# A change to a kernel

A Trainium2 kernel in raw Bass for eight cores. Each change is traced through the code before it is run; then its result is given, and at the end why.

## The inputs

From the reference program:

~~~python
D_MODEL = 1024
BATCH = 8
SEQ = 2048
DEPTH = 2
MEM_LEN = 256
XA_HEADS = 4
XA_HEAD_DIM = D_MODEL // XA_HEADS
D_FF = 2816
FOURIER_WIDTH = D_MODEL // 2
FOURIER_GROUPS = 4
FOURIER_GC = FOURIER_WIDTH // FOURIER_GROUPS
CONV_WIDTH = D_MODEL // 2
CONV_GROUPS = 4
CONV_GC = CONV_WIDTH // CONV_GROUPS
CONFORMER_K = 31
EVEN_IN = FOURIER_WIDTH + 2 * CONV_WIDTH
EVEN_MIX = FOURIER_WIDTH + CONV_WIDTH
SHORT_WIDTH = D_MODEL
SHORT_K = 3
N_EVEN = (DEPTH + 1) // 2
N_ODD = DEPTH // 2
N_NORMS = 8
EPS = 1e-6
HALF = 0.5
kernel_name = "hybrid_fourier_conformer_shortconv_encoder"
def setup_inputs(seed: int = 0) -> dict:
    key = jax.random.key(seed)
    ks = jax.random.split(key, 24)
    f32 = jnp.float32
    def nrm(k, shape, fan_in):
        return jax.random.normal(k, shape, f32) * (fan_in ** -0.5)
    def gain(k, shape):
        return 1.0 + 0.05 * jax.random.normal(k, shape, f32)
    def bias(k, shape):
        return 0.02 * jax.random.normal(k, shape, f32)
    return {
        "x": jax.random.normal(ks[0], (BATCH, SEQ, D_MODEL), f32),
        "mem": jax.random.normal(ks[1], (BATCH, MEM_LEN, D_MODEL), f32),
        "norm_g": gain(ks[2], (DEPTH, N_NORMS, D_MODEL)),
        "mem_norm_g": gain(ks[3], (DEPTH, D_MODEL)),
        "ffn_w_gate": nrm(ks[4], (DEPTH, 2, D_MODEL, D_FF), D_MODEL),
        "ffn_w_up": nrm(ks[5], (DEPTH, 2, D_MODEL, D_FF), D_MODEL),
        "ffn_w_down": nrm(ks[6], (DEPTH, 2, D_FF, D_MODEL), D_FF),
        "xa_wq": nrm(ks[7], (DEPTH, D_MODEL, D_MODEL), D_MODEL),
        "xa_wkv": nrm(ks[8], (DEPTH, D_MODEL, 2 * D_MODEL), D_MODEL),
        "xa_wo": nrm(ks[9], (DEPTH, D_MODEL, D_MODEL), D_MODEL),
        "ev_w_in": nrm(ks[10], (N_EVEN, D_MODEL, EVEN_IN), D_MODEL),
        "ev_fourier_w": nrm(ks[11], (N_EVEN, FOURIER_GROUPS, FOURIER_GC, FOURIER_GC), FOURIER_GC),
        "ev_dw_w": nrm(ks[12], (N_EVEN, CONFORMER_K, CONV_WIDTH), CONFORMER_K),
        "ev_dw_b": bias(ks[13], (N_EVEN, CONV_WIDTH)),
        "ev_gn_g": gain(ks[14], (N_EVEN, CONV_WIDTH)),
        "ev_gn_b": bias(ks[15], (N_EVEN, CONV_WIDTH)),
        "ev_w_out": nrm(ks[16], (N_EVEN, EVEN_MIX, D_MODEL), EVEN_MIX),
        "od_w_in": nrm(ks[17], (N_ODD, D_MODEL, 3 * SHORT_WIDTH), D_MODEL),
        "od_conv_w": nrm(ks[18], (N_ODD, SHORT_K, SHORT_WIDTH), SHORT_K),
        "od_w_out": nrm(ks[19], (N_ODD, SHORT_WIDTH, D_MODEL), SHORT_WIDTH),
    }
~~~

## The kernel

This version passes the check below. Parts that the changes do not touch are left out, as marked.

~~~python
import numpy as np
import concourse.bass as bass
import concourse.mybir as mybir
from concourse.bass_utils import run_bass_kernel_spmd
F32 = mybir.dt.float32
BF16 = mybir.dt.bfloat16
AF = mybir.ActivationFunctionType
ALU = mybir.AluOpType
AX = mybir.AxisListType
D = 1024
S = 2048
DFF = 2816
# ... lines 13 to 15 left out
TB = 512
# ... lines 17 to 66 left out
def panel_specs():
# ... lines 68 to 70 left out
    for l in range(L):
        for f in range(2):
            for j in range(NJ):
                for nm, gu in (("ffn_w_gate", "g"), ("ffn_w_up", "u")):
                    specs.append((("gu", l, f, j, gu), 1024,
# ... lines 76 to 142 left out
        self.before = before.at if before else {}
    def tick(self, *key):
        self.n += 1
        self.at[key] = self.n
        return 1
# ... lines 148 to 161 left out
class Ring:
# ... lines 163 to 166 left out
        self.before = before.at if before else {}
# ... lines 168 to 175 left out
    def take(self, w, key, sem=None, last=None):
        while self.nxt in self.held:
            self.nxt = (self.nxt + 1) % self.n
        i = self.nxt
        self.nxt = (i + 1) % self.n
        self.free(w, i)
        self.until[i] = (sem, last) if sem is not None else None
        self.at[key] = i
        return i
    def take_pair(self, w, key, sem, last):
        while True:
            p = (self.nxt + 1) // 2 % (self.n // 2)
            self.nxt = (2 * p + 2) % self.n
            if 2 * p not in self.held and 2 * p + 1 not in self.held:
                break
        for i in (2 * p, 2 * p + 1):
            self.free(w, i)
            self.until[i] = (sem, last)
        self.at[key] = p
        return p
    def take_pair_at(self, w, p, key, sem, last):
        for i in (2 * p, 2 * p + 1):
            self.free(w, i)
            self.until[i] = (sem, last)
        self.at[key] = p
        return p
KV_FROM = (0, 2, 6, 10, 16)
def panel_order():
    order = []
    for l in range(L):
        for hf in range(2):
            for j in range(NJ):
                order += [(("gu", l, 0, j, "g"), hf), (("gu", l, 0, j, "u"), hf)]
# ... lines 209 to 226 left out
        for hf in range(2):
            for j in range(NJ):
                order += [(("gu", l, 1, j, "g"), hf), (("gu", l, 1, j, "u"), hf)]
    return order
def build(before=None):
# ... lines 232 to 248 left out
    TS = [sb("ts%d" % i, OFF_X + i * 3072, [3, TB], BF16) for i in range(3)]
# ... lines 250 to 252 left out
    KP1 = [sb("kp1_%d" % i, OFF_X + 21504 + i * 2048, [TB], F32) for i in range(2)]
    KP5 = [sb("kp5_%d" % i, OFF_X + 25600 + i * 2048, [TB], F32) for i in range(2)]
    KU2 = [sb("ku2_%d" % i, OFF_X + 29696 + i * 2048, [TB], F32) for i in range(2)]
    KU3 = [sb("ku3_%d" % i, OFF_X + 33792 + i * 2048, [TB], F32) for i in range(2)]
# ... lines 257 to 259 left out
    SS = [sb("s%d" % i, OFF_S + i * 2048, [TB], F32) for i in range(2)]
# ... lines 261 to 269 left out
    PP = [nc.alloc_psum_tensor("pp%d" % i, [128, 2 * TB], F32) for i in range(4)]
    P = [PP[b // 2][:, (b % 2) * TB:(b % 2 + 1) * TB] for b in range(8)]
# ... lines 272 to 280 left out
    FE = ar("FE", 49152, [4, 4, TB], BF16)
# ... lines 282 to 284 left out
    AB = ar("AB", 98304, [4, 4, TB], BF16)
# ... lines 286 to 292 left out
    FB = [ar("FB%d" % i, 16384 + i * 4096, [4, TB], BF16) for i in range(2)]
# ... lines 294 to 321 left out
    mm = sem("mm")
# ... lines 323 to 328 left out
    gate = sem("gate")
# ... lines 330 to 336 left out
    ca = sem("copy_act")
    cd = sem("copy_dve")
# ... lines 339 to 374 left out
    bank = ring("bank", 8)
# ... lines 376 to 385 left out
    def tbs(tb):
        return slice(tb * TB, (tb + 1) * TB)
    def kk_(kk):
        return slice(kk * 128, (kk + 1) * 128)
    def panel(w, key, tag=0):
        n = where[key, tag]
        w.wait_ge(wsl[n % NSLOT], 16 * (n // NSLOT + 1))
        return SLOTS[n % NSLOT]
# ... lines 394 to 396 left out
    def feed(e, w, upto):
        while fed[0] < min(upto, len(order)):
            n = fed[0]
            if n >= NSLOT:
# ... lines 401 to 405 left out
                if was[0] == "gu":
# ... lines 407 to 448 left out
    def xn_ready(w, u, t0, t1):
        for t in range(t0, t1):
            if u == 0 and t < 8:
                by = cd if head_by_dve(t) else ca
                w.wait_ge(by, by["ht", t])
            elif turned_by_dve(u, t):
                w.wait_ge(xt[t % 4], xt[t % 4]["x", u, t])
            else:
                w.wait_ge(ca, ca["xt", u, t])
    def head_by_dve(t):
        return t in (0, 2)
    def square_sum(e, w, src, col, scale, key):
        s = sring.take(w, ("sq",) + key, sq, key)
# ... lines 462 to 492 left out
    def dve_pre(e, w, u, t):
# ... lines 494 to 499 left out
        i = xring.take(w, ("x", u, t))
        if u == 0 and t < 8:
            xring.until[i] = (mm, ("turn", t))
# ... lines 503 to 531 left out
    def tile_turn_pe(e, w, u, t, fixed):
# ... lines 533 to 535 left out
        if fixed:
            p = bank.take_pair_at(w, TURNS, ("xt", u, t), ca, ("xt", u, t))
        else:
            p = bank.take_pair(w, ("xt", u, t), ca, ("xt", u, t))
# ... lines 540 to 584 left out
            w.wait_ge(xnt, xnt["x", u, NT - 1 if u > 0 else 7])
            sp_gain(e, 1, subs[u + 1][1] * 8 + subs[u + 1][3], gt1, "pre", u + 1)
    def tail_act(e, w, u, n, last):
        if n == 1:
            act_sq_pre(e, w, u, last)
    def tail_pool(e, w, u, n, last):
        if n == 1:
            pool_pre(e, w, u, last)
    def tail_dve(e, w, u, n, last):
        if n == 1:
            dve_pre(e, w, u, last - 1)
        if n == 3:
            dve_pre(e, w, u, last)
    def tail_sp(e, w, u, last):
        sp_turn(e, w, u, last - 1)
        sp_turn(e, w, u, last)
    def chain_act(e, w, u, t, t0, half):
        act_sq_post(e, w, u, t, half)
        if u + 1 < NU and t > t0 and not held_post(u, t):
            act_sq_pre(e, w, u + 1, t - 1)
    def chain_pool(e, w, u, t, t0, half):
        pool_post(e, w, u, t, half)
        if u + 1 < NU and t > t0 and not held_post(u, t):
            pool_pre(e, w, u + 1, t - 1)
    def chain_dve(e, w, u, t, t0):
        if u + 1 < NU and t > t0 + 1:
            dve_pre(e, w, u + 1, t - 2)
        if not held_post(u, t):
            dve_post(e, w, u, t)
    def chain_sp(e, w, u, t, t0):
        if u + 1 < NU and t > t0 + 1:
            sp_turn(e, w, u + 1, t - 2)
        if subs[u][0] == "ffn":
            sp_store(e, w, u, t)
            if t + 4 < NT:
                sp_load(e, w, u, t + 4)
    def lo(hf):
        return slice(32 * hf, 32 * hf + 16)
    def hi(hf):
        return slice(32 * hf + 16, 32 * hf + 32)
    def tg(t):
        return slice(4 * t, 4 * t + 4)
    def part(groups, k0):
        return [XN[:, groups, k0 + k, :] for k in range(4)]
    def sums(sa):
        return [sa[:, :, k, :] for k in range(4)]
    def after_att(u, hf):
        return hf == 0 and u > 0 and subs[u - 1][0] == "att"
    def held_post(u, t):
        return subs[u][0] == "ffn" and (t == 7 or t == NT - 1 and u + 1 < NU and subs[u + 1][0] == "ffn")
    def late_tile(u, hf):
        if hf:
            return (u, 7)
        return (u - 1, NT - 1) if u > 0 else None
    def late_pre(u, hf):
        if after_att(u, hf):
            return range(11, NT)
        if hf:
            return range(6, 8) if u + 1 < NU else range(0)
        return range(NT - 2, NT) if u > 0 else range(0)
    def key_no(u, hf, j):
        return NJ * (2 * ffns.index(u) + hf) + j
    def half_sums_dve(e, w, u, hf):
        if u > 0 and hf == 0 and subs[u - 1][0] == "att":
            for t in range(2, 6):
                w.wait_ge(xs[t], xs[t][u - 1, t])
        xn_ready(w, u, 8 * hf, 8 * hf + 8)
        a11, a12 = XN[:, lo(hf), 0:4, :], XN[:, lo(hf), 4:8, :]
        a21, a22 = XN[:, hi(hf), 0:4, :], XN[:, hi(hf), 4:8, :]
        if hf == 1:
            w.wait_ge(mm, mm["p7", u, 0, NJ - 1])
        elif u > 0 and subs[u - 1][0] == "ffn":
            w.wait_ge(mm, mm["p7", u - 1, 1, NJ - 1])
        e.tensor_tensor(out=SA1[:, :, :, :], in0=a21, in1=a22, op=ALU.add).then_inc(ssum.h, ssum.tick(u, hf, 1))
        w.wait_ge(ssum, ssum[u, hf, 1])
        e.tensor_tensor(out=SA2[:, :, :, :], in0=SA1[:, :, :, :], in1=a11, op=ALU.subtract).then_inc(ssum.h, ssum.tick(u, hf, 2))
        e.tensor_tensor(out=a21, in0=a11, in1=a21, op=ALU.subtract).then_inc(ssum.h, ssum.tick(u, hf, 3))
        w.wait_ge(ssum, ssum[u, hf, 2])
        e.tensor_tensor(out=SA4[:, :, :, :], in0=a12, in1=SA2[:, :, :, :], op=ALU.subtract).then_inc(ssum.h, ssum.tick(u, hf, 4))
    def turn_pe(e, w, t):
# ... lines 665 to 671 stand in the diff
    def turned(p):
        return PP[p][:, :].rearrange("p (k a r) -> p k a r", k=8, a=4)
    def turn_act(e, w, t):
        w.wait_ge(mm, mm["turn", t])
        e.activation(out=xn_tile(t), in_=turned(bank["turn", t]), func=AF.Copy).then_inc(ca.h, ca.tick("ht", t))
    def turn_dve(e, w, t):
        w.wait_ge(mm, mm["turn", t])
        e.tensor_copy(out=xn_tile(t), in_=turned(bank["turn", t])).then_inc(cd.h, cd.tick("ht", t))
    def tile_sums_dve(e, w, t):
        def key(n):
            return (0, 0, n) if t == 7 else (0, 0, n, t)
        xn_ready(w, 0, t - 4, t - 3)
        xn_ready(w, 0, t, t + 1)
        a11, a12 = XN[:, tg(t - 4), 0:4, :], XN[:, tg(t - 4), 4:8, :]
        a21, a22 = XN[:, tg(t), 0:4, :], XN[:, tg(t), 4:8, :]
        s1, s2, s4 = SA1[:, tg(t - 4), :, :], SA2[:, tg(t - 4), :, :], SA4[:, tg(t - 4), :, :]
        e.tensor_tensor(out=s1, in0=a21, in1=a22, op=ALU.add).then_inc(ssum.h, ssum.tick(*key(1)))
        w.wait_ge(ssum, ssum[key(1)])
        e.tensor_tensor(out=s2, in0=s1, in1=a11, op=ALU.subtract).then_inc(ssum.h, ssum.tick(*key(2)))
        e.tensor_tensor(out=a21, in0=a11, in1=a21, op=ALU.subtract).then_inc(ssum.h, ssum.tick(*key(3)))
        w.wait_ge(ssum, ssum[key(2)])
        e.tensor_tensor(out=s4, in0=a12, in1=s2, op=ALU.subtract).then_inc(ssum.h, ssum.tick(*key(4)))
    def head_tiles(u, t):
        return (6 + 2 * t, 7 + 2 * t) if u == 0 and 1 <= t <= 4 else ()
    def ring_free(w, u, hf, j):
        n = key_no(u, hf, j)
        if n >= 3:
            v, h, jp = ffns[(n - 3) // (2 * NJ)], (n - 3) // NJ % 2, (n - 3) % NJ
            w.wait_ge(mm, mm["p4", v, h, jp])
        if hf == 0 and j < 3 and u > 0 and subs[u - 1][0] == "att":
            w.wait_ge(xs[j], xs[j][u - 1, j])
            w.wait_ge(xnt, xnt["x", u, 2])
    def col_sums_dve(e, w, u, hf, j):
        l, f = subs[u][1], subs[u][2]
        g, up = panel(w, ("gu", l, f, j, "g"), hf), panel(w, ("gu", l, f, j, "u"), hf)
        ts = TS[key_no(u, hf, j) % 3]
        ring_free(w, u, hf, j)
        e.tensor_tensor(out=ts[:, 2, :], in0=up[:, TB:2 * TB], in1=up[:, 0:TB], op=ALU.subtract).then_inc(tsum_a.h, tsum_a.tick(u, hf, j, 3))
        w.wait_ge(tsum_a, tsum_a[u, hf, j, 3])
        e.tensor_tensor(out=ts[:, 1, :], in0=ts[:, 2, :], in1=g[:, 0:TB], op=ALU.add).then_inc(tsum_a.h, tsum_a.tick(u, hf, j, 2))
        e.tensor_tensor(out=up[:, 0:TB], in0=up[:, 0:TB], in1=g[:, 0:TB], op=ALU.subtract).then_inc(tsum_b.h, tsum_b.tick(u, hf, j, 1))
        w.wait_ge(tsum_a, tsum_a[u, hf, j, 2])
        e.tensor_tensor(out=ts[:, 0, :], in0=g[:, TB:2 * TB], in1=ts[:, 1, :], op=ALU.subtract).then_inc(tsum_b.h, tsum_b.tick(u, hf, j, 4))
    def quarter(e, b, wt, mov, start):
        for k in range(4):
            ins = e.matmul(P[b], lhsT=wt[:, kk_(k)], rhs=mov[k], start=start and k == 0, stop=k == 3, skip_group_check=not start)
        return ins
    def p4_pe(e, w, u, hf, j):
        w.wait_ge(tsum_b, tsum_b[u, hf, j, 4])
        w.wait_ge(keep, keep["u3", u, hf, j])
# ... lines 722 to 741 stand in the diff
                quarter(e, b, ts[:, 1, :], sums(SA2), False).then_inc(mm.h, mm.tick("p6", u, hf, j))
                w.wait_ge(ssum, ssum[u, hf, 4])
                w.wait_ge(keep, keep["p5", u, hf, j])
                quarter(e, c, up[:, TB:2 * TB], sums(SA4), False).then_inc(mm.h, mm.tick("p3", u, hf, j))
                give(("gu", l, f, j, "g"), hf, "p3", u, hf, j)
                give(("gu", l, f, j, "u"), hf, "p3", u, hf, j)
                if j:
                    p4_pe(e, w, u, hf, j - 1)
                w.wait_ge(keep, keep["u2", u, hf, j])
                quarter(e, b, ts[:, 2, :], part(hi(hf), 0), False).then_inc(mm.h, mm.tick("p7", u, hf, j))
            for t in range(8 * hf, 8 * hf + 8):
                p = bank.take_pair(w, ("out", u, t), xres, (u, t))
                for nb in range(2):
                    for j in range(NJ):
                        w.wait_ge(prod, prod[u, j, t // 4])
                        w.wait_ge(wd[j], wd[j][u])
                        ins = e.matmul(P[2 * p + nb], lhsT=H[:, j, tr(t % 8)], rhs=WD[:, j, tbs(nb)], start=j == 0, stop=j == NJ - 1)
                    ins.then_inc(mm.h, mm.tick("out", u, t, nb))
                    if t == 8 * hf and nb == 0:
                        p4_pe(e, w, u, hf, NJ - 1)
                for h in head_tiles(u, t - 1):
                    tile_turn_pe(e, w, 0, h, False)
    def keep_act(e, w, name, dst, b, u, hf, j):
        w.wait_ge(mm, mm[{"p1": "p1", "p5": "p5", "u2": "p6", "u3": "p7"}[name], u, hf, j])
        e.activation(out=dst[:, :], in_=P[b], func=AF.Copy).then_inc(keep.h, keep.tick(name, u, hf, j))
    def silu_act(e, w, u, hf, j, second):
        tb = 2 * hf + second
        if second:
            w.wait_ge(mm, mm["p4", u, hf, j])
        else:
            w.wait_ge(comb, comb["c11", u, hf, j])
        s = sring.take(w, ("g", u, j, tb), prod, (u, j, tb))
        e.activation(out=SS[s][:, :], in_=P[bank["b" if second else "a", u, hf, j]], func=AF.Silu).then_inc(gate.h, gate.tick(u, j, tb))
    def ffn_act(e, w, u):
        if u > 0 and subs[u - 1][0] == "att":
            for t in range(5, 10):
                w.wait_ge(xs[t], xs[t][u - 1, t])
        for hf in range(2):
            for j in range(NJ):
                if j == 0 and after_att(u, hf):
                    act_sq_post(e, w, u - 1, NT - 1, False)
                    w.wait_ge(xnt, xnt["x", u, 9])
                if j in (1, 3) and late_pre(u, hf):
                    act_sq_pre(e, w, u + hf, late_pre(u, hf)[-2 if j == 1 else -1])
                if j >= 2:
                    w.wait_ge(comb, comb["c11", u, hf, j - 2])
                    w.wait_ge(comb, comb["c22", u, hf, j - 2])
                    w.wait_ge(comb, comb["c12", u, hf, j - 2])
                if u == 0 and hf == 1 and j == 0:
                    w.wait_ge(xnt, xnt["x", 0, NT - 1])
                b, c = bank["b", u, hf, j], bank["c", u, hf, j]
                keep_act(e, w, "p1", KP1[j % 2], b, u, hf, j)
                keep_act(e, w, "p5", KP5[j % 2], c, u, hf, j)
                keep_act(e, w, "u2", KU2[j % 2], b, u, hf, j)
                silu_act(e, w, u, hf, j, 0)
                if j:
                    silu_act(e, w, u, hf, j - 1, 1)
                if j >= 2:
                    w.wait_ge(prod, prod[u, j - 2, 2 * hf + 1])
                keep_act(e, w, "u3", KU3[j % 2], b, u, hf, j)
            silu_act(e, w, u, hf, NJ - 1, 1)
            for t in range(8 * hf, 8 * hf + 8):
                chain_act(e, w, u, t, 8 * hf, True)
                for h in head_tiles(u, t - 1):
                    tile_turn_act(e, w, 0, h)
                for h in head_tiles(u, t):
                    act_sq_pre(e, w, 0, h)
    def down_rows(j):
        return range(j - 1 + (j >= 9) + (j >= 15), j + (j >= 8) + (j >= 14)) if j < NJ - 1 else ()
    def ffn_pool(e, w, u, l, f):
        for hf in range(2):
            for j in range(NJ):
                if j == 0 and after_att(u, hf):
                    pool_post(e, w, u - 1, NT - 1, False)
                if hf == 0 and j:
                    if u > 0:
                        w.wait_ge(mm, mm["out", u - 1, NT - 1, 1])
                    for c in down_rows(j):
                        rows(e, ("row", "ffn_w_down", (l, f), c), WD[:, c, :], wd[c], (u,))
                freed(e, w, 2)
# ... lines 822 to 831 left out
    def h1_dve(e, w, u, hf, j):
        tb = 2 * hf + 1
        w.wait_ge(gate, gate[u, j, tb])
# ... lines 835 to 837 left out
    def ffn_dve(e, w, u):
        for hf in range(2):
            for j in range(NJ):
# ... lines 841 to 845 left out
                w.wait_ge(mm, mm["p2", u, hf, j])
                w.wait_ge(keep, keep["p1", u, hf, j])
# ... lines 848 to 855 left out
                w.wait_ge(gate, gate[u, j, 2 * hf])
# ... lines 857 to 883 left out
        for hf in range(2):
# ... lines 885 to 918 left out
    def norm_dve(e, w, l, mt):
        w.wait_ge(rstd, rstd["m", l, mt])
        w.wait_ge(mg, mg[l])
        i = xring.take(w, ("m", l, mt))
# ... lines 923 to 925 left out
    def norm_pe(e, w, l, mt):
        i = xring["m", l, mt]
        w.wait_ge(xnt, xnt["m", l, mt])
        p = bank.take_pair(w, ("mt", l, mt), ca, ("mt", l, mt))
# ... lines 930 to 936 left out
    def kv_pe(e, w, l, c):
        wt = panel(w, ("lin", "xa_wkv", l, c))
        for mt in range(2):
            w.wait_ge(ca, ca["mt", l, mt])
        b = bank.take(w, ("kv", l, c), ca, ("kv", l, c))
# ... lines 942 to 947 left out
    def scores_pe(e, w, l, h, part_):
        wt = [panel(w, ("wqt", l, 2 * h + dc)) for dc in range(2)]
        w.wait_ge(ca, ca["kv", l, 2 * h + 1])
        p = bank.take_pair_at(w, TURNS, ("aw", l, h, part_), ca, ("aw", l, h, part_))
# ... lines 952 to 965 left out
    def values_pe(e, w, l, h, mt):
        wt = [panel(w, ("row", "xa_wo", l, 2 * h + dc)) for dc in range(2)]
        w.wait_ge(ca, ca["kv", l, 8 + 2 * h + 1])
        p = bank.take_pair_at(w, TURNS, ("vw", l, h, mt), ca, ("vw", l, h, mt))
# ... lines 970 to 1009 left out
    def glu_pe(e, w, u, k, tb):
        wg = panel(w, ("lin", "ev_w_in", 0, 8 + k))
        wv = panel(w, ("lin", "ev_w_in", 0, 4 + k))
        xn_ready(w, u, 4 * tb, 4 * tb + 4)
        b = bank.take(w, ("g", u, k, tb), gate, (u, k, tb))
        group(e, P[b], [(wg[:, kk_(kk)], XN[:, 16 * tb:16 * tb + 16, kk, :]) for kk in range(8)]).then_inc(mm.h, mm.tick("g", u, k, tb))
        b = bank.take(w, ("u", u, k, tb), prod, (u, k, tb))
# ... lines 1017 to 1020 left out
    def glu_act(e, w, u, k, tb):
        w.wait_ge(mm, mm["g", u, k, tb])
        s = sring.take(w, ("g", u, k, tb), prod, (u, k, tb))
        e.activation(out=SS[s][:, :], in_=P[bank["g", u, k, tb]], func=AF.Sigmoid).then_inc(gate.h, gate.tick(u, k, tb))
    def glu_dve(e, w, u, k, tb):
        w.wait_ge(gate, gate[u, k, tb])
# ... lines 1027 to 1030 left out
        e.tensor_tensor(out=CC[:, 16 + tb * TB:16 + (tb + 1) * TB], in0=P[bank["u", u, k, tb]], in1=SS[s][:, :],
# ... lines 1032 to 1039 left out
    def spread_dve(e, w, k, h):
        pnl = panel(w, ("tz", k, h))
# ... lines 1042 to 1048 left out
    def fin_pe(e, w, g, tb):
        wt = panel(w, ("lin", "ev_w_in", 0, g))
        b = bank.take(w, ("uf", g, tb), ca, ("uf", g, tb))
# ... lines 1052 to 1059 left out
    def conv_pe(e, w, i, kb):
        w.wait_ge(blk, blk[i, 1])
        w.wait_ge(spread, spread[i, kb // 2])
        b = bank.take(w, ("cv", i, kb), ca if kb % 2 == 0 else cd, ("cv", i, kb))
# ... lines 1064 to 1074 left out
    def conv_dve(e, w, i, kb):
# ... lines 1076 to 1078 left out
        e.tensor_copy(out=YT[:, kb, :, :].rearrange("p b c -> p c b"), in_=P[bank["cv", i, kb]].rearrange("p (c b) -> p c b", c=8)
                      ).then_inc(cd.h, cd.tick("cv", i, kb))
    def back_dve(e, w, i):
        w.wait_ge(ca, ca["cv", i, 2])
        w.wait_ge(cd, cd["cv", i, 3])
# ... lines 1084 to 1096 left out
    def centre_pe(e, w, i):
        w.wait_ge(ones, ones["mean"])
        w.wait_ge(convb, convb[i])
        for tb in range(4):
            b = bank.take(w, ("mu", i, tb), cen, (i, tb))
# ... lines 1102 to 1111 left out
        for hf in range(2):
# ... lines 1113 to 1115 left out
    def scale_pe(e, w, i):
        for tb in range(4):
            w.wait_ge(cen2, cen2[i, tb // 2])
            b = bank.take(w, ("var", i, tb), lnv, (i, tb))
# ... lines 1120 to 1123 left out
        for hf in range(2):
# ... lines 1125 to 1131 left out
        for hf in range(2):
# ... lines 1133 to 1139 left out
        for hf in range(2):
# ... lines 1141 to 1144 left out
    def fold_dve(e, w, g):
# ... lines 1146 to 1153 left out
        for kind, op in ((0, ALU.add), (2, ALU.subtract)):
            e.tensor_tensor(out=FE[:, kind, g, :], in0=ev[:, 0:TB], in1=ev[:, H1:TB:-1], op=op).then_inc(fold_.h, fold_.tick("f", kind, g))
        e.tensor_copy(out=E5[:, g:g + 1], in_=ev[:, TB:TB + 1]).then_inc(fold_.h, fold_.tick("e5", g))
        w.wait_ge(fold_, fold_["o", g])
        e.tensor_tensor(out=FE[:, 1, g, 1:TB], in0=od[:, 1:TB], in1=od[:, H1 - 1:TB:-1], op=ALU.subtract).then_inc(fold_.h, fold_.tick("f", 1, g))
        e.tensor_tensor(out=FE[:, 3, g, 0:TB - 1], in0=od[:, 1:TB], in1=od[:, H1 - 1:TB:-1], op=ALU.add).then_inc(fold_.h, fold_.tick("f", 3, g))
        e.tensor_copy(out=FE[:, 3, g, TB - 1:TB], in_=od[:, TB:TB + 1]).then_inc(fold_.h, fold_.tick("all", g))
# ... lines 1161 to 1175 left out
    def channel_pe(e, w, g):
# ... lines 1177 to 1179 left out
        for tt in range(4):
            b = bank.take(w, ("ab", tt, g), ca if by_act(tt) else cd, ("ab", tt, g))
# ... lines 1182 to 1184 left out
    def middle_pe(e, w):
        b = bank.take(w, ("ab5",), ca, ("ab5",))
# ... lines 1187 to 1189 left out
        b = bank.take(w, ("fk",), ca, ("fk",))
# ... lines 1191 to 1202 left out
    def channel_dve(e, w, g):
        for tt in (1, 3):
            w.wait_ge(conv1, conv1[3]) if tt == 1 else w.wait_ge(scl, scl[3, 1])
            w.wait_ge(mm, mm["ab", tt, g])
            e.tensor_copy(out=AB[:, tt, g, :], in_=P[bank["ab", tt, g]]).then_inc(cd.h, cd.tick("ab", tt, g))
    def seq_pe(e, w, par):
        acc = []
        for g in range(4):
            acc.append(bank.take(w, ("fb", par, g), ca if by_act(g) else cd, ("fb", par, g)))
            bank.held.add(acc[g])
        for ki in range(2):
            kind = 2 * par + ki
            for ttp in range(2):
                wt = panel(w, ("dft", kind, ttp))
                for g in range(4):
                    for ti in range(2):
                        tt = 2 * ttp + ti
                        w.wait_ge(ca if by_act(tt) else cd, (ca if by_act(tt) else cd)["ab", tt, g])
# ... lines 1221 to 1224 left out
        if par == 0:
            w.wait_ge(ca, ca["ab5"])
            for g in range(4):
                e.matmul(P[acc[g]], lhsT=AB5[0:1, g, :], rhs=CB[0:1, CB_ALT:CB_ALT + TB], start=False, stop=True).then_inc(
# ... lines 1229 to 1240 left out
    def seq_dve(e, w, par):
        for g in (1, 3):
            seq_done(w, par, g)
            e.tensor_copy(out=FB[par][:, g, :], in_=P[bank["fb", par, g]]).then_inc(cd.h, cd.tick("fb", par, g))
    def fourier_pe(e, w, par):
        for g in range(4):
            w.wait_ge(ca if by_act(g) else cd, (ca if by_act(g) else cd)["fb", par, g])
            b = bank.take(w, ("ya", par, g, 0), ca, ("ya", par, g, 0))
            e.matmul(P[b], lhsT=CB[:, CB_FW + g * 128:CB_FW + (g + 1) * 128], rhs=FB[par][:, g, :], start=True, stop=True).then_inc(
                mm.h, mm.tick("ya", par, g, 0))
            b = bank.take(w, ("ya", par, g, 1), cd, ("ya", par, g, 1))
            e.matmul(P[b], lhsT=CB[:, CB_FWR + g * 128:CB_FWR + (g + 1) * 128], rhs=FB[par][:, g, :], start=True, stop=True).then_inc(
                mm.h, mm.tick("ya", par, g, 1))
        if par == 0:
            w.wait_ge(ca, ca["fk"])
            b = bank.take(w, ("yk",), cd, ("yk",))
# ... lines 1257 to 1263 left out
    def fourier_dve(e, w, par):
        for g in range(4):
            w.wait_ge(mm, mm["ya", par, g, 1])
            b = bank["ya", par, g, 1]
            if par == 0:
                ins = e.tensor_copy(out=YA[:, g, H1 + 2:S:2], in_=P[b][:, TB - 1:0:-1])
            else:
                ins = e.tensor_copy(out=YA[:, g, H1 + 1:S:2], in_=P[b][:, TB - 1::-1])
            ins.then_inc(cd.h, cd.tick("ya", par, g, 1))
        if par == 0:
            w.wait_ge(mm, mm["yk"])
            e.tensor_copy(out=YA[:, :, H1], in_=P[bank["yk",]][:, 0:4]).then_inc(cd.h, cd.tick("yk"))
    def even_pe(e, w, u, l):
# ... lines 1277 to 1325 left out
        for t in range(NT):
            p = bank.take_pair(w, ("out", u, t), xres, (u, t))
            for nb in range(2):
                beside_pe(e, w, u, l, t, nb)
                for n, kk in enumerate((4, 5, 6, 7, 0, 1, 2, 3)):
                    if kk < 4:
                        w.wait_ge(ca, ca["ya", 1, kk, 0])
                        w.wait_ge(cd, cd["ya", 1, kk, 1])
# ... lines 1334 to 1513 left out
    def odd_gated_pe(e, w, u, i, hf):
        wb = panel(w, ("lin", "od_w_in", 0, i), hf)
        for tb in (2 * hf, 2 * hf + 1):
            b = bank.take(w, ("b", i, tb), yo, (i, tb))
            group(e, P[b], [(wb[:, kk_(kk)], XN[:, 16 * tb:16 * tb + 16, kk, :]) for kk in range(8)]).then_inc(mm.h, mm.tick("b", i, tb))
        give(("lin", "od_w_in", 0, i), hf, "b", i, 2 * hf + 1)
    def odd_pe(e, w, u, l):
        for hf in range(2):
            for i in range(8):
                wc = panel(w, ("lin", "od_w_in", 0, 8 + i), hf)
                wv = panel(w, ("lin", "od_w_in", 0, 16 + i), hf)
                for tb in (2 * hf, 2 * hf + 1):
                    xn_ready(w, u, 4 * tb, 4 * tb + 4)
# ... lines 1527 to 1532 left out
                    b = bank.take(w, ("g", u, i, tb), gate, (u, i, tb))
                    group(e, P[b], [(wc[:, kk_(kk)], XN[:, 16 * tb:16 * tb + 16, kk, :]) for kk in range(8)]).then_inc(mm.h, mm.tick("g", u, i, tb))
                    b = bank.take(w, ("u", u, i, tb), prod, (u, i, tb))
# ... lines 1536 to 1545 left out
        for t in range(NT):
            p = bank.take_pair(w, ("out", u, t), xres, (u, t))
# ... lines 1548 to 1554 left out
    def odd_act(e, w, u, l):
        for hf in range(2):
            for i in range(8):
# ... lines 1558 to 1565 left out
                for tb in (2 * hf, 2 * hf + 1):
# ... lines 1567 to 1569 left out
                    s = sring.take(w, ("g", u, i, tb), prod, (u, i, tb))
                    e.activation(out=SS[s][:, :], in_=P[bank["g", u, i, tb]], func=AF.Copy).then_inc(gate.h, gate.tick(u, i, tb))
# ... lines 1572 to 1595 left out
    def odd_gated_dve(e, w, u, i, hf):
        tt = TT[i % 2]
        w.wait_ge(tap, tap[i, hf, 2])
        for tb in (2 * hf, 2 * hf + 1):
            w.wait_ge(mm, mm["b", i, tb])
            b = bank["b", i, tb]
            lo = tb * TB
            m = TB
            t0 = lo - (0 if hf == 0 else HS - 1)
            if tb == 1:
                m = TB - 1
                e.tensor_copy(out=BE[:, i:i + 1], in_=P[b][:, TB - 1:TB]).then_inc(yo.h, yo.tick("be", i))
            e.tensor_tensor(out=YO[:, i, lo:lo + m], in0=P[b][:, 0:m], in1=tt[:, t0:t0 + m], op=ALU.mult).then_inc(yo.h, yo.tick(i, tb))
        if hf == 1:
            e.tensor_tensor(out=YO[:, i, HS - 1:HS], in0=BE[:, i:i + 1], in1=tt[:, 0:1], op=ALU.mult).then_inc(yo.h, yo.tick("last", i))
    def odd_dve(e, w, u, l):
        for hf in range(2):
            for i in range(8):
# ... lines 1614 to 1622 left out
                for tb in (2 * hf, 2 * hf + 1):
                    if hf == 0 and i == 0:
                        tail_dve(e, w, u, 1 + 2 * tb, NT - 1)
                    w.wait_ge(gate, gate[u, i, tb])
                    w.wait_ge(mm, mm["u", u, i, tb])
                    s = sring["g", u, i, tb]
                    o = 1 + tb * TB if hf == 0 else 2 + tb * TB - HS
                    e.tensor_tensor(out=cv[:, o:o + TB], in0=P[bank["u", u, i, tb]], in1=SS[s][:, :], op=ALU.mult).then_inc(
# ... lines 1631 to 1644 left out
        for hf in range(2):
# ... lines 1646 to 1678 left out
    def scores_of_pe(e, w, u, l, s):
        p = bank.take_pair(w, ("sc", u, s), pn, (u, s))
        xn_ready(w, u, s, s + 1)
# ... lines 1682 to 1686 left out
    def probs_pe(e, w, u, l, t):
        w.wait_ge(pn, pn[u, t])
        p = bank.take_pair_at(w, TURNS, ("pt", u, t), ca, ("pt", u, t))
# ... lines 1690 to 1698 left out
    def out_pe(e, w, u, l, t):
        p = bank.take_pair(w, ("out", u, t), xres, (u, t))
# ... lines 1701 to 1715 left out
                tile_turn_pe(e, w, u, 13, True)
            if 1 <= s < NT:
                probs_pe(e, w, u, l, s - 1)
            if s >= 2:
                out_pe(e, w, u, l, s - 2)
            if s in (2, 3):
                tile_turn_pe(e, w, u, 12 + s, True)
        bank.held.clear()
    def exps_act(e, w, u, s):
        c = SA + 12 * (s % 4)
        p = bank["sc", u, s]
        w.wait_ge(rowmax, rowmax[u, s])
        for h in range(4):
            sl = PP[p][:, h * MEM:(h + 1) * MEM]
            e.activation(out=sl, in_=sl, func=AF.Exp, bias=st(c + h), accum_out=st(c + 4 + h)).then_inc(expo.h, expo.tick(u, s, h))
    def att_act(e, w, u, l):
        tile_turn_act(e, w, u, 12)
        tail_act(e, w, u, 1, NT - 1)
        tile_turn_act(e, w, u, 13)
        for s in range(NT + 2):
            if s in (3, 4):
                tile_turn_act(e, w, u, 11 + s)
            if 0 <= s - 3:
                act_sq_post(e, w, u, s - 3, False)
            if 0 <= s - 4:
                act_sq_pre(e, w, u + 1, s - 4)
            if s < NT:
                exps_act(e, w, u, s)
            if 0 <= s - 1 < NT:
                probs_act(e, w, u, l, s - 1)
    def maxima_dve(e, w, u, s):
        c = SA + 12 * (s % 4)
        w.wait_ge(mm, mm["sc", u, s, 1])
        e.tensor_reduce(out=st(c, 4), in_=heads(bank["sc", u, s]), axis=AX.X, op=ALU.max, negate=True).then_inc(
            rowmax.h, rowmax.tick(u, s))
    def probs_dve(e, w, u, l, t):
        c = SA + 12 * (t % 4)
        p = bank["sc", u, t]
        w.wait_ge(expo, expo[u, t, 3])
        e.reciprocal(out=st(c + 8, 4), in_=st(c + 4, 4)).then_inc(rsum.h, rsum.tick(u, t))
        w.wait_ge(rsum, rsum[u, t])
        if t >= 2:
            w.wait_ge(mm, mm["pt", u, t - 2])
        rs = st(c + 8, 4).rearrange("p (a b) -> p a b", b=1).to_broadcast([128, 4, MEM])
        e.tensor_tensor(out=PN[l][t % 2][:, :].rearrange("p (h m) -> p h m", h=4), in0=heads(p), in1=rs, op=ALU.mult).then_inc(
            pn.h, pn.tick(u, t))
    def att_dve(e, w, u, l):
        tail_dve(e, w, u, 1, NT - 1)
        for s in range(NT + 2):
            if s == 1:
                tail_dve(e, w, u, 3, NT - 1)
            if 0 <= s - 1 < NT:
                probs_dve(e, w, u, l, s - 1)
            if 0 <= s - 5 < 11:
                dve_pre(e, w, u + 1, s - 5)
            if s == 16:
                half_sums_dve(e, w, u + 1, 0)
            if s < NT:
                maxima_dve(e, w, u, s)
            if s == 17:
                col_sums_dve(e, w, u + 1, 0, 0)
            if 0 <= s - 3:
                dve_post(e, w, u, s - 3)
    def att_pool(e, w, u, l):
        tail_pool(e, w, u, 1, NT - 1)
        for s in range(NT + 2):
            if 0 <= s - 3:
                pool_post(e, w, u, s - 3, False)
            if 0 <= s - 4:
                pool_pre(e, w, u + 1, s - 4)
    def att_sp(e, w, u, l):
        tail_sp(e, w, u, NT - 1)
        sp_tables(e, w, u)
        for t in range(NT):
            if 1 <= t < 12:
                sp_turn(e, w, u + 1, t - 1)
            sp_store(e, w, u, t)
    with nc.Block() as block:
        @block.tensor
        def _(e):
# ... lines 1796 to 1801 stand in the diff
                elif kind == "att":
                    att_pe(e, w, u, l)
                elif l == 0:
                    even_pe(e, w, u, l)
                else:
                    odd_pe(e, w, u, l)
        @block.scalar
        def _(e):
            w = Waits(e)
            sp_gain(e, 1, 0, gt1, "pre", 0)
            for t in range(8):
                act_sq_pre(e, w, 0, t)
                if t == 2:
                    turn_act(e, w, 1)
                if t >= 4:
                    turn_act(e, w, t - 1)
            turn_act(e, w, 7)
            for u, (kind, l, f, _a, _b) in enumerate(subs):
                if kind == "ffn":
                    ffn_act(e, w, u)
                elif kind == "att":
                    att_act(e, w, u, l)
                elif l == 0:
                    even_act(e, w, u, l)
                else:
                    odd_act(e, w, u, l)
        @block.vector
        def _(e):
            w = Waits(e)
            e.memset(ONESC[:, :], 1.0 / 128.0).then_inc(ones.h, ones.tick("mean"))
            e.memset(st(NST - 1), -0.5).then_inc(ones.h, ones.tick("nh"))
            for t in range(8):
                dve_pre(e, w, 0, t)
                if t in (1, 3):
                    turn_dve(e, w, t - 1)
                if t >= 5:
                    tile_sums_dve(e, w, t - 1)
            col_sums_dve(e, w, 0, 0, 0)
            tile_sums_dve(e, w, 7)
            for u, (kind, l, f, _a, _b) in enumerate(subs):
                if kind == "ffn":
                    ffn_dve(e, w, u)
                elif kind == "att":
                    att_dve(e, w, u, l)
                elif l == 0:
                    even_dve(e, w, u, l)
                else:
                    odd_dve(e, w, u, l)
        @block.gpsimd
        def _(e):
            w = Waits(e)
            e.dma_start(out=IDM[:, :], in_=idd).then_inc(idl.h, 16)
# ... lines 1854 to 1860 stand in the diff
                if kind == "ffn":
                    ffn_pool(e, w, u, l, f)
                elif kind == "att":
                    att_pool(e, w, u, l)
                elif l == 0:
                    even_pool(e, w, u, l)
                else:
                    odd_pool(e, w, u, l)
        @block.sync
        def _(e):
            w = Waits(e)
            for t in range(8):
                load_head(e, w, t)
            e.dma_start(out=CF[:, :], in_=cfd).then_inc(cfl.h, 16)
            for u, (kind, l, f, _a, _b) in enumerate(subs):
                if kind == "ffn":
                    ffn_sp(e, w, u)
                elif kind == "att":
                    att_sp(e, w, u, l)
                elif l == 0:
                    even_sp(e, w, u, l)
                else:
                    odd_sp(e, w, u, l)
            for t in range(NT):
                w.wait_ge(yst[t], 16)
    return nc, made
_NC_CACHE = {}
def run(inputs, cores=NCORES, trace=False):
    inp = {k_: np.asarray(v, dtype=np.float32) for k_, v in inputs.items()}
    wflat = pack_weights(inp)
    cf, cb, gt = pack_consts(inp)
    if "nc" not in _NC_CACHE:
        _first, counts = build()
        _NC_CACHE["nc"], _again = build(counts)
    nc = _NC_CACHE["nc"]
    in_maps = []
    for b in range(cores):
        in_maps.append({
            "x": np.ascontiguousarray(inp["x"][b]),
            "mem": np.ascontiguousarray(inp["mem"][b]),
            "wflat": wflat, "cf": cf, "cb": cb, "gt": gt, "idm": np.eye(128, dtype=np.float32),
        })
    res = run_bass_kernel_spmd(nc, in_maps, core_ids=list(range(cores)), trace=trace)
    out = np.stack([np.asarray(res.results[b]["y"]) for b in range(cores)], axis=0)
    return out.astype(np.float32), res
def kernel(**inputs):
    out, _ = run(inputs)
    return out
~~~

## The check

Each version is built for the chip and then run in the instruction-level simulator with its race detector on. The run must end, and the outputs must be finite and agree with the reference within bounds. A version can fail by a data race, a semaphore race, a deadlock, NaN or inf, wrong values, a read of memory that it has not written, or a refusal by the build. The simulator fills memory that was never written with NaN and refuses most reads of bytes that still belong to an earlier tile. The race detector takes semaphore waits and drains, with what follows from them, as order. Queue order serves between TensorE's matmuls and transposes, except in the row-tile case below; on another engine it does not order a compute instruction's write after an earlier compute instruction's read, whatever the distance. It also counts as data races, when nothing orders them, two engines on one PSUM bank and 32-partition quadrant, reads included; two matmuls from different row tiles of one tiling mode into one bank and quadrant; and two Pool instructions in which different Q7 cores both read or both write the same 16 partitions, the cores being counted from each operand's start partition. A wait on an engine's compute instruction covers its earlier compute instructions. Most reads of SBUF or PSUM bytes last written under another tensor's name are refused, padding included.

## Change 1, to the kernel above

~~~diff
--- before.py
+++ after.py
@@ -665,7 +665,10 @@
         i = xring["x", 0, t]
         w.wait_ge(idl, 16)
         w.wait_ge(xnt, xnt["x", 0, t])
-        p = bank.take_pair(w, ("turn", t), cd if head_by_dve(t) else ca, ("ht", t))
+        if t < 6:
+            p = bank.take_pair(w, ("turn", t), cd if head_by_dve(t) else ca, ("ht", t))
+        else:
+            p = bank.take_pair_at(w, 1, ("turn", t), ca, ("ht", t))
         for kk in range(8):
             ins = e.matmul(PP[p][:, kk_(kk)], lhsT=XNT[i][:, kk_(kk)], rhs=IDM[:, :], start=True, stop=True)
         ins.then_inc(mm.h, mm.tick("turn", t))
@@ -722,20 +725,33 @@
         ts = TS[key_no(u, hf, j) % 3]
         b = bank["b", u, hf, j]
         quarter(e, b, ts[:, 0, :], part(hi(hf), 4), False).then_inc(mm.h, mm.tick("p4", u, hf, j))
+    def p1_pe(e, w, u, hf, j, g):
+        xn_ready(w, u, 8 * hf, 8 * hf + 4)
+        b = bank.take(w, ("b", u, hf, j), gate, (u, j, 2 * hf + 1))
+        quarter(e, b, g[:, 0:TB], part(lo(hf), 0), True).then_inc(mm.h, mm.tick("p1", u, hf, j))
+    def p2_pe(e, w, u, hf, j, g):
+        a = bank.take(w, ("a", u, hf, j), gate, (u, j, 2 * hf))
+        quarter(e, a, g[:, TB:2 * TB], part(lo(hf), 4), True).then_inc(mm.h, mm.tick("p2", u, hf, j))
+    def head_columns(u, hf):
+        return 2 if u == 0 and hf == 0 else 0
+    def head_column_pe(e, w, j):
+        g = panel(w, ("gu", 0, 0, j, "g"), 0)
+        p1_pe(e, w, 0, 0, j, g)
+        p2_pe(e, w, 0, 0, j, g)
     def ffn_pe(e, w, u, l, f):
         for hf in range(2):
             for j in range(NJ):
                 g, up = panel(w, ("gu", l, f, j, "g"), hf), panel(w, ("gu", l, f, j, "u"), hf)
                 ts = TS[key_no(u, hf, j) % 3]
-                xn_ready(w, u, 8 * hf, 8 * hf + 4)
-                b = bank.take(w, ("b", u, hf, j), gate, (u, j, 2 * hf + 1))
-                quarter(e, b, g[:, 0:TB], part(lo(hf), 0), True).then_inc(mm.h, mm.tick("p1", u, hf, j))
+                if j >= head_columns(u, hf):
+                    p1_pe(e, w, u, hf, j, g)
+                b = bank["b", u, hf, j]
                 c = bank.take(w, ("c", u, hf, j), prod, (u, j, 2 * hf))
                 w.wait_ge(ssum, ssum[u, hf, 1])
                 w.wait_ge(tsum_b, tsum_b[u, hf, j, 1])
                 quarter(e, c, up[:, 0:TB], sums(SA1), True).then_inc(mm.h, mm.tick("p5", u, hf, j))
-                a = bank.take(w, ("a", u, hf, j), gate, (u, j, 2 * hf))
-                quarter(e, a, g[:, TB:2 * TB], part(lo(hf), 4), True).then_inc(mm.h, mm.tick("p2", u, hf, j))
+                if j >= head_columns(u, hf):
+                    p2_pe(e, w, u, hf, j, g)
                 w.wait_ge(ssum, ssum[u, hf, 2])
                 w.wait_ge(tsum_a, tsum_a[u, hf, j, 2])
                 w.wait_ge(keep, keep["p1", u, hf, j])
@@ -1796,6 +1812,8 @@
             w = Waits(e)
             for t in range(8):
                 turn_pe(e, w, t)
+                if t in (5, 6):
+                    head_column_pe(e, w, t - 5)
             for u, (kind, l, f, _a, _b) in enumerate(subs):
                 if kind == "ffn":
                     ffn_pe(e, w, u, l, f)
@@ -1854,7 +1872,7 @@
             feed(e, w, 2)
             for t in range(8):
                 pool_pre(e, w, 0, t)
-                if t == 3:
+                if t == 2:
                     feed(e, w, 4)
             feed(e, w, NSLOT)
             for u, (kind, l, f, _a, _b) in enumerate(subs):
~~~

### Trace

1. The hunks in order.
 - `turn_pe`: tiles 6 and 7 take pair 1 (PSUM banks 2 and 3) by `take_pair_at` instead of the next pair, released by `ca["ht", t]`.
 - `ffn_pe`: the p1 and p2 quarters move into helpers. For u=0, hf=0, j=0,1 they are not issued in the column loop, and b comes from `bank["b", u, hf, j]`.
 - Tensor block: `head_column_pe` for columns 0 and 1 after `turn_pe` 5 and 6. Touches XN, panel g, banks, and the `mm` ticks p1 and p2.
 - Pool block: panels 2 and 3 are fed after tile 2 rather than tile 3.

2. Bank walk at the head. Turns 0 to 5 take pairs 0,1,2,3,0,1, leaving `nxt` = 4. Column 0: b = 4, a = 5, `nxt` = 6. Turn 6 takes pair 1 and leaves `nxt` alone. Column 1: b = 6, a = 7, `nxt` = 0. Turn 7 takes pair 1. In `ffn_pe`, c of column 0 is bank 0 and c of column 1 is bank 1. Column 2 takes 2,3,4, column 3 takes 5,6,7, column 4 takes 0,1,2.

3. Does each take meet a drained bank? Banks 4 and 5 held turn 2, with release `cd["ht", 2]`; 6 and 7 held turn 3, release `ca["ht", 3]`. Turn 6 waits for `ca["ht", 5]`, turn 7 for `ca["ht", 6]`; `head_by_dve` names only 0 and 2, so the literal `ca` is right for both. Banks 0 and 1 wait for `ca["ht", 4]`, and column 2's banks 2 and 3 for `ca["ht", 7]`. All go through `self.free(w, i)`. The Trainium skill's PSUM page makes a same-bank access by two engines an error even for reads; here ACT drains turn 5 from banks 2 and 3 while TensorE writes 4 and 5, which are different banks.

4. Can the group in bank 4 lose its partial sum before p6 adds to it? The PSUM page says a first matmul clears the bits of its whole bank in the written quadrants. Between p1 of column 0 and p6 of column 0, TensorE writes bank 5 (a0), banks 2 and 3 (turns 6 and 7), 6 and 7 (column 1) and 0 (c0). None is bank 4, so the bits stay set. Likewise bank 6 for column 1: turn 7 and all of column 0's work use 0, 2, 3, 4 and 5. The add into b also waits for `keep["p1", u, hf, j]` as before.

5. Are the operands of the early quarters ready? p1 calls `xn_ready(w, 0, 0, 4)`: cd ht 0, ca ht 1, cd ht 2, ca ht 3. `part(lo(0), 0)` and `part(lo(0), 4)` read groups 0 to 15, which are exactly tiles 0 to 3, so p2 is covered by p1's wait on the same queue. `tile_sums_dve` writes XN only as `a21`, at `tg(t)` for t = 4 to 7, groups 16 to 31. `col_sums_dve` writes `up[:, 0:TB]` and TS, and only reads g. So neither moving nor stationary operand is altered after loading.

6. Panel waits: column 0's g is n=0, column 1's g is n=2 in `order`. `panel` waits for the slot's 16 on the DMA. Pool feeds 0 and 1 before tile 0, and 2 and 3 after `pool_pre` 2. Does moving that feed one tile forward remove a guard on slots 2 and 3? In `feed`, the printed waiting branch begins at `n >= NSLOT`; below it these are first uses of their slots. The offsets of SLOTS are left out; no printed line has another tensor there at the head.

7. Could the head stop? TensorE stands in column 0 until ht 3. `turn_act(e, w, 3)` comes in ACT's t=4 trip and needs `mm["turn", 3]`, already issued. Column 1 needs panel 2 from Pool. DVE's `tile_sums_dve` for tiles 4 and 5 needs turns 4 and 5, before column 0; tile 6's needs turn 6, after column 0. `dve_pre` may wait for a turn to release an xring slot, but neither head column waits for later DVE work: cd ht 2 is in DVE's trip t=3. No circle closes.

8. The two-pass ticks. p1 and p2 of columns 0 and 1 now get smaller `mm` counts than turn 7 or p5. Waiters look up by key, and TensorE increments in its program order. ACT waits for p1 and separately p5; DVE waits for p2 and `keep["p1"]`. Lines 848 to 855 of `ffn_dve` are left out, so whether a read of c rested on p2 following p5 there cannot be seen; c12 also needs p3, and P5 reaches SBUF through `keep`, which has its own p5 wait.

9. Steady columns. Column 2's a is bank 4, released by gate (0, 0, 1): ACT's silu in trip 1, after p4 of column 0, which TensorE issues in column 1. Column 3's b is bank 5, gate (0, 0, 0). Column 3's c is bank 6, gate (0, 1, 1): ACT's trip 2, fed by p4 of column 1, issued in TensorE's column 2. That silu needs a `sring` slot freed by prod (0, 0, 1), which ACT in trip 2 awaits anyway before u3. Previously the same bank age was met at column 3's a, a few instructions later; the wait can still be met with nothing from column 3. Column 4's b waits for prod of column 0.

10. Tail of the half. Before, column j began at 3j; now, from column 2, at 3j − 4. The last column takes banks 3,4,5, and `nxt` = 6, against 7,0,1 and `nxt` = 2. The out pairs start at 3 instead of 1: the same walk rotated by four banks. Out t=0 takes c19 and a19 in both; p4 of the last column falls in bank 3, while out t=2 is the first to want that bank, after it is issued.

11. The rotation meets fixed pair TURNS later. `take_pair_at` calls `free` on both banks, so a different last user only changes which `xres`, `ca` or other release is awaited. Non-FFN `dve_post` runs within its own chain, not held past attention's start. Where even_pe sets `bank.held` is left out, so a clash of held accumulators with TURNS cannot be excluded or shown.

12. Other columns: `head_columns` gives 0 for hf=1 and u>0, so p1, c/p5, p2 keep their order. For j=0,1 `bank["b", ...]` was recorded by the early take. Release by `give` stays on p3, later on TensorE's queue than the early reads of g.

13. Weighing. The riskiest new access is the early p1 into banks 4 and 6 with an open sum across turns 6 and 7; it is closed by `take_pair_at(w, 1, ...)` keeping those turns on banks 2 and 3 and by the ring's releases. What remains is the rotation's effect on unseen held-bank lines. The forecast is that the version passes.

Verdict before the run: it passes the check (chance of passing: 86 in 100).

### Result

The version passed the check. It also gave the right result on a Trainium2 chip.

## Why change 1 passed

A near version deadlocked:

~~~text
DeadlockException: Deadlock detected!
simulate(): machine quiescent with 5 timeline(s) still parked — deadlock:
  Core 0: ACT waits for PE, PE waits for ACT.
  Core 0: ACT is stuck at I-14800 (EventSemaphore, just before kernel.py:779): s_mm (Sem100) is 12 and must be >= 13. PE I-281 (Matmult, kernel.py:717) would add 1, but comes 6 instructions after I-275, where PE is stuck; 1954 more instructions would add to it.
  Core 0: PE is stuck at I-275 (EventSemaphore, just before kernel.py:717): s_gate (Sem122) is 0 and must be >= 3. ACT I-14806 (Activation, kernel.py:787) would add 1, but comes 6 instructions after I-14800, where ACT is stuck; 399 more instructions would add to it.
[cut]
~~~

From that version to this one:

~~~diff
--- before.py
+++ after.py
@@ -666,5 +666,8 @@
         w.wait_ge(idl, 16)
         w.wait_ge(xnt, xnt["x", 0, t])
-        p = bank.take_pair(w, ("turn", t), cd if head_by_dve(t) else ca, ("ht", t))
+        if t < 6:
+            p = bank.take_pair(w, ("turn", t), cd if head_by_dve(t) else ca, ("ht", t))
+        else:
+            p = bank.take_pair_at(w, 1, ("turn", t), ca, ("ht", t))
         for kk in range(8):
             ins = e.matmul(PP[p][:, kk_(kk)], lhsT=XNT[i][:, kk_(kk)], rhs=IDM[:, :], start=True, stop=True)
~~~

The danger is a ring cycle. Column 0's b is taken early and freed only by `gate` for (0, 0, 1). That silu waits for p4 of column 0, which TensorE issues in column 1. Column 0's c, taken in `ffn_pe`, must therefore not receive b's bank.

After turn 5 `nxt` is 4, and column 0 takes b = 4 and a = 5. In the near version turn 6's `take_pair` moves on to banks 6 and 7, column 1 takes 0 and 1, and turn 7 takes 2 and 3. `nxt` is then 4, so c of column 0 gets bank 4.

The message fits. The third gate tick is (0, 0, 1), after (0, 0, 0) and (0, 1, 0): "s_gate (Sem122) is 0 and must be >= 3". TensorE had made 12 `mm` ticks: eight turns and four early quarters. The 13th is p5 of column 0, for which ACT waits.

Here `bank.take_pair_at(w, 1, ("turn", t), ca, ("ht", t))` leaves `nxt` alone. Column 1 gets 6 and 7, and c of column 0 gets bank 0, freed by `ca["ht", 4]`, which needs nothing from the columns. The rule comes from the code: a ring take must not wait for a release that needs the taker's own later instructions.

The trace in hindsight. Step 2 decided it: "leaves `nxt` alone" puts c of column 0 on bank 0, and step 3 names the release of that bank, `ca["ht", 4]`, which needs no column. Step 13 credits `take_pair_at` with protecting an open sum from turns 6 and 7. In the near version those turns land on banks 6, 7, 2 and 3, which hold no open sum then; what the line prevents is c waiting for b's bank.

Step 11 is false in "Non-FFN `dve_post` runs within its own chain": `att_dve` stops at s - 3 = 14, so attention's tile 15 is posted outside it.

Steps 6, 8 and 11 rested on left-out lines (slot offsets, DVE reads, held banks). The pass settles these doubts for the simulator; the chip run gave the right result.

To carry over. When ring takes are moved earlier while other takes stay behind, walk the ring pointer through the new order and check that no take lands on a bank whose release needs later instructions of the same engine.
